# A change to a kernel

A Trainium2 kernel in raw Bass. Each change is traced through the code before it is run; then its result is given, and at the end why.

## The inputs

From the reference program:

~~~python
D_MODEL = 1024
BATCH = 1
SEQ = 512
DEPTH = 1
GRID_W = 64
MLA_HEADS = 8
MLA_NOPE = 64
MLA_ROPE = 32
MLA_V = 64
MLA_QK = MLA_NOPE + MLA_ROPE
Q_LORA = 256
KV_LORA = 128
MLA_WIDTH = MLA_HEADS * MLA_V
ROPE_THETA = 10000.0
Q_BLOCK = 128
NA_HEADS = 8
NA_DH = 64
NA_WIDTH = NA_HEADS * NA_DH
NA_KR_MAX = 8
NA_KC = 16
MIX_WIDTH = MLA_WIDTH + NA_WIDTH
OFF_CQ = 0
OFF_CKV = OFF_CQ + Q_LORA
OFF_KPE = OFF_CKV + KV_LORA
OFF_NA = OFF_KPE + MLA_ROPE
IN_COLS = OFF_NA + 3 * NA_WIDTH
N_GROUPS = 4
EXPERTS_PER_GROUP = 4
N_EXPERTS = N_GROUPS * EXPERTS_PER_GROUP
TOP_K_IN_GROUP = 2
D_EXPERT = 256
EPS = 1e-6
kernel_name = 'hybrid_mla_natten_hiermoe_encoder'
_drawn_inputs = setup_inputs
def setup_inputs(seed: int = 0) -> dict:
    key = jax.random.key(seed)
    ks = jax.random.split(key, 24)
    L, D = DEPTH, D_MODEL
    f32 = jnp.float32
    def nrm(k, shape, scale):
        return jax.random.normal(k, shape, f32) * scale
    def gain(k, shape):
        return 1.0 + 0.05 * jax.random.normal(k, shape, f32)
    return {
        'x': jax.random.normal(ks[0], (BATCH, SEQ, D), f32),
        'g_mix_norm': gain(ks[1], (L, D)),
        'w_in': nrm(ks[2], (L, D, IN_COLS), D ** -0.5),
        'g_q_a': gain(ks[3], (L, Q_LORA)),
        'w_q_b': nrm(ks[4], (L, Q_LORA, MLA_HEADS * MLA_QK), Q_LORA ** -0.5),
        'g_kv_a': gain(ks[5], (L, KV_LORA)),
        'w_kv_b': nrm(ks[6], (L, KV_LORA, MLA_HEADS * (MLA_NOPE + MLA_V)), KV_LORA ** -0.5),
        'g_mla_q': gain(ks[7], (L, MLA_QK)),
        'g_mla_k': gain(ks[8], (L, MLA_QK)),
        'g_na_q': gain(ks[9], (L, NA_DH)),
        'g_na_k': gain(ks[10], (L, NA_DH)),
        'na_rpb': nrm(ks[11], (L, NA_HEADS, 2 * NA_KR_MAX - 1, 2 * NA_KC - 1), 0.1),
        'g_mla_out': gain(ks[12], (L, MLA_WIDTH)),
        'g_na_out': gain(ks[13], (L, NA_WIDTH)),
        'w_out': nrm(ks[14], (L, MIX_WIDTH, D), MIX_WIDTH ** -0.5),
        'g_ffn_norm': gain(ks[15], (L, D)),
        'w_router_group': nrm(ks[16], (L, D, N_GROUPS), D ** -0.5),
        'b_router_group': nrm(ks[17], (L, N_GROUPS), 0.01),
        'w_router_expert': nrm(ks[18], (L, D, N_EXPERTS), D ** -0.5),
        'b_router_expert': nrm(ks[19], (L, N_EXPERTS), 0.01),
        'w_gate': nrm(ks[20], (L, N_EXPERTS, D, D_EXPERT), D ** -0.5),
        'w_up': nrm(ks[21], (L, N_EXPERTS, D, D_EXPERT), D ** -0.5),
        'w_down': nrm(ks[22], (L, N_EXPERTS, D_EXPERT, D), D_EXPERT ** -0.5),
    }
def setup_inputs(seed=0):
    import zlib
    import numpy as np
    out = dict(_drawn_inputs(seed))
    spreads = {}
    factors = {'b_router_group': 16.044, 'b_router_expert': 8.0}
    for name, (base, spread) in spreads.items():
        noise = np.random.default_rng([zlib.crc32(name.encode()), seed]).standard_normal(out[name].shape)
        drawn = base * np.exp(spread * noise) if base else spread * noise
        out[name] = __import__('jax').numpy.asarray(drawn.astype(out[name].dtype))
    for name, factor in factors.items():
        out[name] = (out[name] * factor).astype(out[name].dtype)
    return out
~~~

## The kernel

This version passes the check below. Parts that the changes do not touch are left out, as marked.

~~~python
import math
import numpy as np
import concourse.bass as bass
from concourse import mybir
from contextlib import ExitStack
P = 128
SEQ, D_MODEL = 512, 1024
T = SEQ // P
KD = D_MODEL // P
GRID_W = 64
ROWS = SEQ // GRID_W
TCOLS = GRID_W // T
ROPE_BASE = 10000.0
H = 8
NOPE, ROPE, DV = 64, 32, 64
QK = NOPE + ROPE
Q_LORA, KV_LORA = 256, 128
LAT = Q_LORA + KV_LORA + ROPE
DH = 64
NAW = H * DH
IN_COLS = LAT + 3 * NAW
KR_MAX, KC = 8, 16
RPB_R, RPB_C = 2 * KR_MAX - 1, 2 * KC - 1
RPB_N = H * RPB_R * RPB_C
RPB_PAD = 8
RB_RUN = (ROWS - 1) * RPB_C + 2 * KC
HALF = P // 2
WIN = [(max(P * t - HALF, 0), min(P * t + P + HALF, SEQ)) for t in range(T)]
G, EPG = 4, 4
E = G * EPG
# ... lines 31 to 33 left out
C_MIX, C_LAT, C_OUT, C_FFN = 0, 8, 11, 19
C_QG, C_KG, C_NQ, C_NK = 27, 28, 29, 30
NCOL = 31
# ... lines 37 to 39 left out
CAP, BLK = 96, 32
# ... lines 41 to 44 left out
K_TRI, K_ONE, K_E, K_BASE, K_I = 0, P, 2 * P, 2 * P + E, 2 * P + 2 * E
# ... lines 46 to 49 left out
NK = K_MINE + ITEMS
# ... lines 51 to 53 left out
def build(nc, x, cols_d, rows_d, rope_d, rpb_d, consts_d, w_in_lat, w_in_k, w_in_q, w_in_v, w_qb, w_kvb, w_out, w_r,
# ... lines 55 to 59 left out
    AX = mybir.AxisListType
    ctx = ExitStack()
    with ctx:
        def sem(name):
            return ctx.enter_context(nc.semaphore(name))
# ... lines 65 to 67 left out
        def at(kb, *shape, parts=P):
            n = math.prod(shape)
            a = arena[0:parts, int(kb * KB):int(kb * KB) + n]
            if len(shape) == 2:
                return a.rearrange("p (a b) -> p a b", a=shape[0])
            if len(shape) == 3:
                return a.rearrange("p (a b c) -> p a b c", a=shape[0], b=shape[1])
            return a
# ... lines 76 to 83 left out
        w_v = at(64, KD, NAW)
# ... lines 85 to 95 left out
        naq = at(147, T, NAW)
        nak = at(155, T, NAW)
        nav = at(163, T, NAW)
        v_sb = at(171, T, H * DV)
        rb = at(187, H, 256)
        naqT = at(179, 4, SEQ)
        nakT = at(187, 4, SEQ)
        sq = [at(195, 768), at(198, 768)]
        sq_qk = [at(140, 768), at(143, 768)]
# ... lines 105 to 115 stand in the diff
        w_r_sb = at(88, KD, G + E)
        konst = at(89, NK)
        w_gu = [at(kb, KD, 2 * F) for kb in (16, 48, 120, 32, 64)]
        w_dn = [at(kb, 2, D_MODEL) for kb in (80, 171, 195, 179, 187)]
        xg = [at(154.9375 + 4.015625 * i, ROW) for i in range(3)]
        xT = [at(147, KD, P), at(167, KD, P)]
# ... lines 122 to 143 left out
        cols = sm(NCOL)
# ... lines 145 to 165 left out
        nmax = sm(2, H)
        ssum = sm(2, 2, H)
        rsum = sm(2, 2, H)
        ms_x1 = sm(T)
        rs_x1 = sm(T)
        ms_o = sm(2, T)
        rs_o = sm(2, T)
        bank = [ctx.enter_context(nc.psum_tensor(f"bank{i}", [P, 512], fp32)) for i in range(8)]
        TPB = [bank[0], bank[1]]
        MMB = bank[2:6]
        SB = [bank[2], bank[3]]
        RB = [bank[4], bank[4], bank[4], bank[2]]
        OB = [bank[4], bank[5]]
        KB_OF = [bank[4], bank[4], bank[4], bank[5]]
        GU = [bank[2], bank[3]]
        YR = [[bank[4], bank[5]], [bank[6], bank[7]]]
        YB = [bank[6], bank[7]]
        s_id, s_cols, s_rows, s_rope = sem("identity_in"), sem("cols_in"), sem("rows_in"), sem("rope_in")
        s_x = [sem(f"x_in{t}") for t in range(T)]
        s_win = [sem(f"w_in_in{g}") for g in range(4)]
        s_wlat = sem("w_lat_first_half_in")
        s_wqb, s_wkvb, s_rb = sem("w_qb_in"), sem("w_kvb_in"), sem("rpb_in")
        s_wo = [sem("w_out_latent_half_in"), sem("w_out_na_half_in")]
        s_wr, s_out = sem("w_router_in"), sem("out_stored")
        s_sqx, s_tp = sem("x_squared"), sem("transposed")
        s_tpe = [sem("bank0_read_by_dve"), sem("bank1_read_by_dve")]
        s_tpa = [sem("bank0_read_by_act"), sem("bank1_read_by_act")]
        s_mm, s_mme = sem("projected"), sem("projection_read")
        s_sqr, s_sqf = sem("squares_ready"), sem("squares_read")
        s_latn = sem("latent_normed")
        s_nan = sem("na_normed")
# ... lines 197 to 206 stand in the diff
        s_k, s_zeros, s_zero = sem("constants_in"), sem("zeros_ready"), sem("slots_zeroed")
        s_pick, s_exps, s_sel = sem("tops_ready"), sem("top_exps_ready"), sem("choice_ready")
        s_rank, s_cnt, s_slot = sem("ranks_ready"), sem("ranks_read"), sem("slots_ready")
        s_counted, s_countr = sem("experts_counted"), sem("expert_counts_read")
        s_most, s_extra, s_final = sem("most_ready"), sem("extra_experts_ready"), sem("final_slots_ready")
        s_disp, s_over = sem("rows_dispatched"), sem("overflow_dispatched")
        s_wgu = [sem(f"w_gate_up_in{r}") for r in range(RING)]
        s_wdn = [sem(f"w_down_in{r}") for r in range(RING)]
        s_xg = [sem(f"item_rows_in{r}") for r in range(3)]
        s_tt, s_te = sem("expert_transposed"), sem("expert_transposes_read")
        s_gu, s_sil, s_hid = sem("gate_up_ready"), sem("silu_ready"), sem("hidden_ready")
        s_dn, s_ya, s_yv = sem("down_ready"), sem("y_left_copied"), sem("y_right_copied")
        s_add = [sem(f"y{r}_added_to_out") for r in range(3)]
# ... lines 220 to 240 stand in the diff
            kind, t, h = order[p]
            if kind in ("nap", "p"):
                u = (MU if kind == "nap" else 0) + t * H + h
                return s_PT[u % 2], u // 2 + 1
            act = kind in BY_ACT
            same = [k[0] not in ("nap", "p") and (k[0] in BY_ACT) == act for k in order[p % 2:p + 1:2]]
            return (s_tpa if act else s_tpe)[p % 2], sum(same)
        roots = [("x", t) for t in range(T)] + [("lat", 0)] + [("qk", t) for t in range(T)] + [("nak", 0), ("naq", 0)]
# ... lines 249 to 255 left out
        NAV = product["nav", 0]
# ... lines 257 to 388 left out
        def _(pool):
            n = [0]
            def link(ins):
                n[0] += 1
                ins.then_inc(c_pool, 1)
                pool.wait_ge(c_pool, n[0])
# ... lines 395 to 439 left out
            for kind, off in ((0, HALF // ROWS), (1, 0), (2, 0)):
                nj = bm_n[kind] // ROWS
                v = bm[kind].rearrange("p h (c r) -> p h c r", r=ROWS)
                for lo, hi in ((0, min(nj, RPB_C - off)), (min(nj, RPB_C - off), nj)):
                    if lo < hi:
                        src = bass.AP(tensor=rb.tensor, offset=rb.offset + RB_RUN - 1 - off - lo,
                                      ap=[list(rb.ap[0]), [256, H], [-1, hi - lo], [-RPB_C, ROWS]])
                        link(nc.gpsimd.tensor_copy(v[:, :, lo:hi, :], src))
                a, b = ((0, nj), (0, nj), (0, 8))[kind]
                link(nc.gpsimd.affine_select(out=v[:, :, a:b, :], in_=v[:, :, a:b, :], compare_op=ALU.is_ge,
                                             fill=NEG, base=8 * (a + off) + 7,
                                             pattern=[[0, H], [8, b - a], [0, ROWS]], channel_multiplier=-1))
                a, b = ((16, 24), (0, nj), (0, nj))[kind]
                link(nc.gpsimd.affine_select(out=v[:, :, a:b, :], in_=v[:, :, a:b, :], compare_op=ALU.is_ge,
                                             fill=NEG, base=120 - 8 * (a + off),
# ... lines 455 to 461 stand in the diff
                inverse_root_of(ms_x1[:, t:t + 1], rs_x1[:, t:t + 1])
            def send(t, k, at_slot, rows, done):
                nc.gpsimd.indirect_dma_start(
                    out=x_dram,
                    out_offset=bass.IndirectOffsetOnAxis(ap=at_slot[:, t, k:k + 1], axis=0),
# ... lines 467 to 530 left out
        def _(act):
# ... lines 532 to 536 left out
            def link(ins):
                n[0] += 1
                ins.then_inc(c_act, 1)
                act.wait_ge(c_act, n[0])
# ... lines 541 to 544 left out
            def projection(name, t, dst, width):
                i = product[name, t]
                act.wait_ge(s_root, root["x", t] + 1)
                act.wait_ge(s_mm, i + 1)
                nc.scalar.activation(dst[:, t, :], product_bank(i)[:, 0:width], ACT.Copy,
                                     scale=rs_x[:, t:t + 1]).then_inc(s_mme, 1)
            def queries_keys(t):
# ... lines 552 to 557 left out
                for b in range(2):
                    act.wait_ge(s_mm, i + 3 + b)
                    src = product_bank(i + 2 + b)[:, :].rearrange("p (h c) -> p h c", h=4)
                    nc.scalar.copy(k_sb[:, t, 4 * b:4 * b + 4, 0:NOPE], src[:, :, 0:NOPE]).then_inc(s_mme, 1)
                    nc.scalar.copy(v_sb[:, t, :].rearrange("p (h c) -> p h c", h=H)[:, 4 * b:4 * b + 4, :],
                                   src[:, :, NOPE:]).then_inc(s_mme, 1)
            def qk_turned(t):
                for w, (dst, col) in enumerate(((kT, C_KG), (qT, C_QG))):
                    for b in range(2):
                        p = turn[("k", "q")[w], t, b]
                        act.wait_ge(s_tp, p + 1)
                        nc.scalar.activation(dst[:, 4 * b:4 * b + 4, t * P:(t + 1) * P],
                                             TPB[p % 2][0:QK, :].rearrange("p (a b) -> p a b", a=4), ACT.Copy,
                                             scale=cols[0:QK, col:col + 1]).then_inc(s_tpa[p % 2], 1)
            def na_turned(name, t):
                dst, col = (nakT, C_NK) if name == "nak" else (naqT, C_NQ)
                p = turn[name, t, 0]
                act.wait_ge(s_tp, p + 1)
# ... lines 576 to 585 stand in the diff
                                          accum_out=ms_x1[:, t:t + 1]))
                act.sem_inc(s_x1sq, 1)
            def h2_rows(t):
                act.wait_ge(s_root, root["x1", t] + 1)
                nc.scalar.activation(h2s[t][:, 0:D_MODEL], x_sb[:, t, :], ACT.Copy, scale=rs_x1[:, t:t + 1]).then_inc(s_h2s, 1)
            def top_exps(t):
                act.wait_ge(s_pick, t + 1)
                r = route[:, t, :]
                nc.scalar.activation(r[:, 68:72], r[:, 0:G], ACT.Exp, bias=r[:, 73:74],
                                     accum_out=r[:, 72:73])
                nc.scalar.activation(r[:, 74:75], r[:, 33:34], ACT.Exp, bias=r[:, 75:76]).then_inc(s_exps, 1)
# ... lines 597 to 603 left out
            for t in range(2, T):
                projection("nak", t, nak, NAW)
            qk_turned(0)
            projection("naq", 0, naq, NAW)
            qk_turned(1)
            projection("naq", 1, naq, NAW)
            projection("naq", 2, naq, NAW)
# ... lines 611 to 638 stand in the diff
                if n_ in (H, H + 1):
                    link(nc.scalar.memzero(Pb[n_ % 2][:, 0:HALF]))
# ... lines 641 to 656 stand in the diff
            x1_squares(T - 1)
            h2_rows(T - 1)
            top_exps(T - 1)
            nc.scalar.activation(junk[:, 0:1], junk[:, 0:1], ACT.Silu)
# ... lines 661 to 674 left out
            def left_y(g):
# ... lines 676 to 679 left out
                nc.scalar.activation(y_sb[g % 3][:, 0:512], YR[g % 2][0][:, :], ACT.Copy,
                                     scale=tag_sb[:, g, 0:1]).then_inc(s_ya, 1)
# ... lines 682 to 695 left out
        def _(dve):
            n = [0]
            def link(ins):
                n[0] += 1
                ins.then_inc(c_dve, 1)
                dve.wait_ge(c_dve, n[0])
# ... lines 702 to 705 left out
            def with_gain(dst, key, blocks, col):
                p = turn[key]
                dve.wait_ge(s_tp, p + 1)
                nc.vector.tensor_tensor(dst, TPB[p % 2][:, 0:blocks * P].rearrange("p (a b) -> p a b", a=blocks),
                                        cols[:, col:col + blocks].unsqueeze(2).to_broadcast([P, blocks, P]),
                                        ALU.mult).then_inc(s_tpe[p % 2], 1)
# ... lines 712 to 737 left out
            def na_means(w, t):
                i = 3 * T + w * T + t
                dve.wait_ge(s_sqr, i + 1)
                nc.vector.tensor_reduce(ms_na[:, w, t, :], sq_qk[i % 2][:, 0:NAW].rearrange("p (h d) -> p h d", h=H),
                                        AX.X, ALU.add).then_inc(s_sqf, 1)
                if t == T - 1:
                    dve.wait_ge(s_sqf, i + 1)
                    nc.vector.tensor_scalar(rs_na[:, w], ms_na[:, w], 1.0 / DH, EPS, ALU.mult, ALU.add).then_inc(s_var, 1)
            def na_norm(w, t):
                v = (nak, naq)[w][:, t, :].rearrange("p (h d) -> p h d", h=H)
                dve.wait_ge(s_root, root[("nak", "naq")[w], 0] + 1)
                nc.vector.tensor_tensor(v, v, rs_na[:, w, t, :].unsqueeze(2).to_broadcast([P, H, DH]),
                                        ALU.mult).then_inc(s_nan, 1)
# ... lines 751 to 763 left out
            def qk_norm(t):
# ... lines 765 to 772 left out
                nc.vector.tensor_copy(k_sb[:, t, :, NOPE:QK], kpr[:, t:t + 1, :].to_broadcast([P, H, ROPE]))
                nc.vector.tensor_tensor(k_sb[:, t, :, 0:NOPE], k_sb[:, t, :, 0:NOPE],
                                        rs_qk[:, t, 2, :].unsqueeze(2).to_broadcast([P, H, NOPE]), ALU.mult).then_inc(s_kn, 1)
            def probs_out(key, u, blocks):
                p = turn[key]
                dve.wait_ge(s_tp, p + 1)
                if u >= 2:
                    dve.wait_ge(s_pv[u % 2], u // 2)
# ... lines 781 to 802 stand in the diff
                kind, t, b = key
                half = 1 if kind == "b" else 0
                dve.wait_ge(s_root, root["o" + kind, t] + 1)
                dve.wait_ge(s_y, group[key] + 1)
                xh = x_sb[:, t, b * 512:(b + 1) * 512]
                nc.vector.scalar_tensor_tensor(xh, YB[b][:, :], rs_o[:, half, t:t + 1], xh,
                                               ALU.mult, ALU.add).then_inc(s_x1, 1)
            def logits_out(t):
                r = route[:, t, :]
                gp, _, gm, gi, em, ei = (r[:, 8 * i:8 * i + 8] for i in range(6))
                kept, gf, ef = r[:, 48:64], r[:, 76:77], r[:, 78:80]
# ... lines 814 to 836 left out
            def ranks_out(t):
# ... lines 838 to 843 left out
                for k in range(TOP):
                    link(nc.vector.tensor_tensor_reduce(out=route[:, t, 112:128], in0=chosen(t, k), in1=early, scale=1.0,
                                                        scalar=0.0, op0=ALU.mult, op1=ALU.add,
                                                        accum_out=slot_f[:, 0, t, k:k + 1]))
                nc.vector.tensor_copy(slots[0][:, t, :], slot_f[:, 0, t, :]).then_inc(s_slot, 1)
            def weights_out(t):
                r = route[:, t, :]
                dve.wait_ge(s_exps, t + 1)
                link(nc.vector.tensor_scalar(r[:, 76:77], r[:, 74:75], 1.0, None, ALU.add))
                link(nc.vector.tensor_tensor(r[:, 77:78], r[:, 76:77], r[:, 72:73], ALU.mult))
                link(nc.vector.reciprocal(h2s[t][:, R_W0:R_W0 + 1], r[:, 77:78]))
                nc.vector.tensor_tensor(h2s[t][:, R_W1:R_W1 + 1], h2s[t][:, R_W0:R_W0 + 1], r[:, 74:75], ALU.mult)
                nc.vector.tensor_copy(h2s[t][:, R_E0:R_E0 + 1], route[:, t, 78:79])
                nc.vector.tensor_copy(h2s[t][:, R_TOK:R_TOK + 1], konst[:, K_ROW + t:K_ROW + t + 1]).then_inc(s_wts, 1)
# ... lines 858 to 885 stand in the diff
                t, h = divmod(n, H)
                lo, hi = WIN[t]
                kind = 0 if t == 0 else 2 if t == T - 1 else 1
                dve.wait_ge(s_S, MU + n + 1)
                dve.wait_ge(s_ex, MU + n - 1)
                nc.vector.tensor_tensor_reduce(out=s_bias[n % 2][:, 0:hi - lo], in0=SB[n % 2][:, 0:hi - lo],
                                               in1=bm[kind][:, h, :], scale=-1.0, scalar=3.0e38,
                                               op0=ALU.add, op1=ALU.min,
# ... lines 894 to 908 stand in the diff
                    side_turn(key)
                if s in ROUTER_AT:
                    logits_out(ROUTER_AT[s])
# ... lines 912 to 920 stand in the diff
            ranks_out(2)
            add_projected(("b", T - 1, 1))
            side_turn(("h2", T - 1, 1))
            logits_out(T - 1)
# ... lines 925 to 1023 left out
        def _(pe):
            def transposes(key, blocks):
                p = turn[key]
                if p >= 2:
                    pe.wait_ge(*bank_read(p - 2))
                for b, s in enumerate(blocks):
                    last = nc.tensor.transpose(TPB[p % 2][0:s.shape[-1], b * P:(b + 1) * P], s, ident)
                last.then_inc(s_tp, 1)
            def four(buf, b):
                return [buf[:, (4 * b + j) * P:(4 * b + j + 1) * P] for j in range(4)]
# ... lines 1034 to 1041 left out
            def bank_free(i):
                if i >= NAV + 2:
                    pe.wait_ge(s_mme, mme_after(i - 2))
                elif 4 <= i < NAV:
                    pe.wait_ge(s_mme, mme_after(i - 4))
            def projection_chunk(name, t, k, w, width):
                i = product[name, t]
                last = nc.tensor.matmul(product_bank(i)[:, 0:width], hT[:, k, t * P:(t + 1) * P], w[:, k, :],
                                        start=(k == 0), stop=(k == KD - 1))
                if k == KD - 1:
                    last.then_inc(s_mm, 1)
            def projection(name, t, w, width, ready):
                pe.wait_ge(ready, 16)
                bank_free(product[name, t])
                for k in range(KD):
                    projection_chunk(name, t, k, w, width)
# ... lines 1058 to 1074 left out
            for t in range(T):
                pe.wait_ge(*bank_read(turn["lat", t, 0]))
                i = product["q0", t]
                for lo, hi, w in ((0, 512, "q"), (512, H * QK, "q"), (0, 512, "kv"), (512, H * (NOPE + DV), "kv")):
                    bank_free(i)
                    for k in ((0, 1) if w == "q" else (2,)):
                        rhs = wqb_sb[:, k, lo:hi] if w == "q" else wkvb_sb[:, lo:hi]
                        last = nc.tensor.matmul(product_bank(i)[:, 0:hi - lo], latT[:, k, t * P:(t + 1) * P], rhs,
# ... lines 1083 to 1101 left out
            def scores(u):
                t, h = divmod(u, H)
                if u >= 2:
                    pe.wait_ge(s_ex, u - 1)
                nc.tensor.matmul(SB[u % 2][:, :], qT[:, h, t * P:(t + 1) * P], kT[:, h, :],
                                 start=True, stop=True).then_inc(s_S, 1)
# ... lines 1108 to 1122 stand in the diff
                else:
                    pe.wait_ge(s_mx, MU + 2 * s)
                for n in (2 * s, 2 * s + 1):
                    t, h = divmod(n, H)
                    lo, hi = WIN[t]
# ... lines 1128 to 1157 stand in the diff
            def out_projection(key, part):
                kind, t, b = key
                half = 1 if kind == "b" else 0
# ... lines 1161 to 1173 stand in the diff
                if part == 1:
                    last.then_inc(s_y, 1)
            def router(t, halves=(0, 1)):
                for b in halves:
                    pe.wait_ge(*bank_read(turn["h2", t, b]))
# ... lines 1179 to 1184 stand in the diff
                        last = nc.tensor.matmul(RB[t][:, 0:G + E], h2T[t % 2][:, k, :], w_r_sb[:, k, :],
                                                start=(k == 0), stop=(k == KD - 1))
                if b == 1:
                    last.then_inc(s_lg, 1)
            def ranks(t):
                pe.wait_ge(s_k, 16)
                pe.wait_ge(s_sel, t + 1)
                for i in range(t + 1):
                    last = nc.tensor.matmul(KB_OF[t][:, 32:32 + E], konst[:, K_ONE:K_ONE + P] if i < t else konst[:, K_TRI:K_TRI + P],
                                            sels[:, i, 0:E], start=(i == 0), stop=(i == t))
                last.then_inc(s_rank, 1)
            pe.wait_ge(s_mme, mme_after(NAV - 1))
            for t in range(T):
                for name in ("k", "q"):
# ... lines 1199 to 1249 stand in the diff
            router(T - 1, (0,))
            side_turn(("h2", T - 1, 1))
            router(T - 1, (1,))
            pe.wait_ge(s_sel, T)
            nc.tensor.matmul(KB_OF[T - 1][:, 32:32 + E], konst[:, K_TRI:K_TRI + P], sels[:, T - 1, 0:E],
                             start=False, stop=True).then_inc(s_rank, 1)
            for t in range(T):
                last = nc.tensor.matmul(bank[3][:, 0:E], konst[:, K_ONE:K_ONE + P], sels[:, t, 0:E],
                                        start=(t == 0), stop=(t == T - 1))
            last.then_inc(s_counted, 1)
            for p in (len(order) - 2, len(order) - 1):
                pe.wait_ge(*bank_read(p))
            def x_turns(g):
                into = YR[1] if g == 1 else TPB
                pe.wait_ge(s_xg[g % 3], 16 * (g // 3 + 1))
                for b in range(2):
                    if g >= 2:
                        pe.wait_ge(s_te, turn_x(g - 1 if g > 2 else 0, b) + 1)
                    for i in range(4):
                        k = 4 * b + i
                        last = nc.tensor.transpose(into[b][:, i * P:(i + 1) * P], xg[g % 3][:, k * P:(k + 1) * P], ident)
# ... lines 1271 to 1332 left out
    cols = np.concatenate([
        by_feature(a["g_mix_norm"][0]), by_feature(a["g_q_a"][0]), by_feature(a["g_kv_a"][0]),
        by_feature(a["g_mla_out"][0]), by_feature(a["g_na_out"][0]), by_feature(a["g_ffn_norm"][0]),
        padded(a["g_mla_q"][0][:NOPE]), padded(a["g_mla_k"][0][:NOPE]),
        padded(a["g_na_q"][0], a["g_na_q"][0]), padded(a["g_na_k"][0], a["g_na_k"][0])], axis=1)
# ... lines 1338 to 1353 left out
    konst = np.concatenate([
        np.triu(np.ones((P, P), f32), 1), np.ones((P, P), f32), np.tile(p[:E], (P, 1)),
        np.tile(CAP * p[:E], (P, 1)), np.tile(p[:EXTRA], (P, 1)), np.tile(p[:E] // EPG, (P, 1)), p[:, None] + P * p[:T] - FAR,
        FAR + FAR * np.stack([p[:, None] >= cut, p[:, None] < cut], axis=2).reshape(P, 2 * ITEMS),
        np.full((P, 1), FAR), (P * p[:ITEMS] + p[:, None]) // CAP], axis=1).astype(f32)
# ... lines 1359 to 1380 left out
~~~

## The check

Each version is built for the chip and then run in the instruction-level simulator with its race detector on. The run must end, and the outputs must be finite and agree with the reference within bounds. A version can fail by a data race, a semaphore race, a deadlock, NaN or inf, wrong values, a read of memory that it has not written, or a refusal by the build. The simulator fills memory that was never written with NaN and refuses most reads of bytes that still belong to an earlier tile. The race detector takes semaphore waits and drains, with what follows from them, as order. Queue order serves between TensorE's matmuls and transposes, except in the row-tile case below; on another engine it does not order a compute instruction's write after an earlier compute instruction's read, whatever the distance. It also counts as data races, when nothing orders them, two engines on one PSUM bank and 32-partition quadrant, reads included; two matmuls from different row tiles of one tiling mode into one bank and quadrant; and two Pool instructions in which different Q7 cores both read or both write the same 16 partitions, the cores being counted from each operand's start partition. A wait on an engine's compute instruction covers its earlier compute instructions. Most reads of SBUF or PSUM bytes last written under another tensor's name are refused, padding included.

## Change 1, to the kernel above

~~~diff
--- before.py
+++ after.py
@@ -105,11 +105,10 @@
         Pb = [at(195, 512), at(197, 512)]
         PT = [at(199, 4, P), at(201, 4, P)]
         s_bias = [at(90.5, 256), at(91.5, 256)]
-        o_lat = at(110, T, NAW)
-        o_na = at(155, 2, NAW)
-        mixTA = [at(140, 4, P), at(142, 4, P)]
+        mixTA = [at(110, 4, P), at(112, 4, P), at(114, 4, P), at(140, 4, P)]
         mixTB = at(144, 4, P)
-        scrap = at(144, NAW)
+        osq = [at(116, 4, P), at(142, 4, P)]
+        osum = at(146, P)
         h2s = [at(92.875 + 4.015625 * t, ROW) for t in range(T)]
         h2T = [at(147, KD, P), at(114, KD, P)]
         junk = at(151, D_MODEL)
@@ -197,10 +196,11 @@
         s_qn, s_kn, s_qr = sem("q_normed"), sem("k_normed"), sem("q_rotated")
         s_bm, s_gc = sem("bias_ready"), sem("gains_scaled")
         s_S = sem("scores_ready")
-        s_mx, s_ex = sem("max_ready"), sem("probs_ready")
+        s_mx, s_ex = sem("max_ready"), sem("exps_ready")
+        s_rs, s_ps = sem("row_scale_ready"), sem("probs_ready")
         s_pv = [sem("even_pv_done"), sem("odd_pv_done")]
         s_PT = [sem("even_probsT_ready"), sem("odd_probsT_ready")]
-        s_oe, s_osq = sem("attn_out_read"), sem("attn_out_squared")
+        s_oe, s_osq, s_osum = sem("attn_out_read"), sem("attn_out_squared"), sem("attn_out_squares_summed")
         s_y, s_x1 = sem("out_projected"), sem("out_projection_added")
         s_x1sq, s_h2s, s_lg, s_lgr = sem("x1_squared"), sem("h2_ready"), sem("logits_ready"), sem("logits_read")
         s_var, s_root = sem("variance_ready"), sem("root_ready")
@@ -220,21 +220,22 @@
         s_wts, s_tag = sem("row_tags_ready"), sem("tile_tags_ready")
         c_act, c_dve, c_pool = sem("act_chain"), sem("dve_chain"), sem("pool_chain")
         MU = T * H
-        NA_TURN = {18 + t: ("nak", t, 0) for t in range(T)} | {23 + t: ("naq", t, 0) for t in range(T)}
-        NA_TURN[30] = ("mixa", 0, 0)
-        SIDE_TURNS = {1: [("mixa", 1, 0)], 3: [("mixa", 2, 0)], 5: [("mixb", 0, 0)], 7: [("mixa", 3, 0)],
-                      8: [("mixb", 1, 0)], 9: [("h2", 0, 0), ("h2", 0, 1)], 11: [("h2", 1, 0), ("h2", 1, 1)],
-                      12: [("mixb", 2, 0)], 15: [("h2", 2, 0), ("h2", 2, 1)]}
+        PAIRS = MU // 2
+        SIDE_A = {9: ("nak", 0, 0), 10: ("nak", 2, 0), 11: ("naq", 0, 0), 13: ("naq", 2, 0)}
+        SIDE_B = {4: ("ms", 0, 0), 8: ("ms", 0, 1), 9: ("nak", 1, 0), 10: ("nak", 3, 0), 11: ("naq", 1, 0),
+                  12: ("ms", 0, 2), 13: ("naq", 3, 0)}
+        SIDE_TURNS = {1: [("ms", 0, 3)], 4: [("ms", 1, 0)], 8: [("ms", 1, 1)], 9: [("h2", 0, 0), ("h2", 0, 1)],
+                      11: [("h2", 1, 0), ("h2", 1, 1)], 12: [("ms", 1, 2)], 15: [("h2", 2, 0), ("h2", 2, 1)]}
         order = [("x", t, b) for t in range(T) for b in range(2)]
         order += [("lat", t, 0) for t in range(T)]
         order += [(w, t, b) for t in range(T) for w in ("k", "q") for b in range(2)]
-        for u in range(MU):
-            order += [NA_TURN[u]] if u in NA_TURN else []
-            order += [("p", *divmod(u, H))]
-        for s in range(MU // 2):
+        for s in range(PAIRS):
+            order += [("p", *divmod(2 * s, H))] + ([SIDE_A[s]] if s in SIDE_A else [])
+            order += [("p", *divmod(2 * s + 1, H))] + ([SIDE_B[s]] if s in SIDE_B else [])
+        for s in range(PAIRS):
             order += [("nap", *divmod(2 * s, H)), ("nap", *divmod(2 * s + 1, H))]
             order += SIDE_TURNS.get(s, [])
-        order += [("mixb", T - 1, 0), ("h2", T - 1, 0), ("h2", T - 1, 1)]
+        order += [("ms", 1, T - 1), ("h2", T - 1, 0), ("h2", T - 1, 1)]
         turn = {key: n for n, key in enumerate(order)}
         BY_ACT = ("k", "q", "nak", "naq")
         def bank_read(p):
@@ -455,7 +456,7 @@
                                              pattern=[[0, H], [-8, b - a], [0, ROWS]], channel_multiplier=1))
             pool.sem_inc(s_bm, 1)
             def out_root(half, t):
-                pool.wait_ge(s_osq, half * T + t + 1)
+                pool.wait_ge(*bank_read(turn["ms", half, t]))
                 inverse_root_of(ms_o[:, half, t:t + 1], rs_o[:, half, t:t + 1])
             def x1_root(t):
                 pool.wait_ge(s_x1sq, t + 1)
@@ -576,10 +577,17 @@
                 nc.scalar.activation(dst[:, :, t * P:(t + 1) * P],
                                      TPB[p % 2][:, :].rearrange("p (a b) -> p a b", a=4), ACT.Copy,
                                      scale=cols[:, col:col + 1]).then_inc(s_tpa[p % 2], 1)
+            def scaled(u, probs):
+                t, h = divmod(u % MU, H)
+                act.wait_ge(s_rs, u + 1)
+                nc.scalar.activation(probs, probs, ACT.Copy,
+                                     scale=rsum[:, t % 2, u // MU, h:h + 1]).then_inc(s_ps, 1)
             def out_squares(half, t):
-                act.wait_ge(s_oe, half * T + t + 1)
-                nc.scalar.activation(junk[:, 0:NAW] if half else scrap, o_na[:, t % 2, :] if half else o_lat[:, t, :], ACT.Square,
-                                     scale=NAW ** -0.5, accum_out=ms_o[:, half, t:t + 1]).then_inc(s_osq, 1)
+                for parity in range(2):
+                    act.wait_ge(s_pv[parity], (MU * half + (t + 1) * H) // 2)
+                act.wait_ge(s_osum, half * T + t)
+                nc.scalar.activation(osq[half], OB[t % 2][:, :].rearrange("p (a b) -> p a b", a=4), ACT.Square,
+                                     scale=NAW ** -0.5).then_inc(s_osq, 1)
             def x1_squares(t):
                 act.wait_ge(s_x1, group["b", t, 1] + 1)
                 link(nc.scalar.activation(junk, x_sb[:, t, :], ACT.Square, scale=D_MODEL ** -0.5,
@@ -611,28 +619,35 @@
             qk_turned(2)
             projection("naq", 3, naq, NAW)
             qk_turned(3)
-            for u in range(MU):
+            def exps(u):
                 t, h = divmod(u, H)
                 act.wait_ge(s_mx, u + 1)
                 if u >= 2:
                     act.wait_ge(s_tp, turn[("p", *divmod(u - 2, H))] + 1)
                 nc.scalar.activation(Pb[u % 2], SB[u % 2][:, :], ACT.Exp, bias=nmax[:, u % 2, h:h + 1],
                                      accum_out=ssum[:, t % 2, 0, h:h + 1]).then_inc(s_ex, 1)
-                if h == 0 and t > 0:
-                    projection("nav", t - 1, nav, NAW)
-                if h == 2 and t > 0:
-                    out_squares(0, t - 1)
-                if u - 1 in NA_TURN and NA_TURN[u - 1][0] in BY_ACT:
-                    if u - 1 == 18:
-                        act.wait_ge(s_bm, 1)
-                    na_turned(*NA_TURN[u - 1][:2])
+            for e in range(PAIRS):
+                s = e - 1
+                if s % 4 == 0 and s > 0:
+                    out_squares(0, s // 4 - 1)
+                exps(2 * e)
+                if s == 9:
+                    act.wait_ge(s_bm, 1)
+                if s in SIDE_A:
+                    na_turned(*SIDE_A[s][:2])
+                exps(2 * e + 1)
+                for u in (2 * e, 2 * e + 1):
+                    scaled(u, Pb[u % 2])
+                if s in SIDE_B and SIDE_B[s][0] in BY_ACT:
+                    na_turned(*SIDE_B[s][:2])
+                if s % 4 == 0 and s > 0:
+                    projection("nav", s // 4 - 1, nav, NAW)
             projection("nav", T - 1, nav, NAW)
-            for n_ in range(MU):
+            def na_exps(n_):
                 t, h = divmod(n_, H)
-                u = MU + n_
                 lo, hi = WIN[t]
                 at0 = lo - P * max(t - 1, 0)
-                act.wait_ge(s_mx, u + 1)
+                act.wait_ge(s_mx, MU + n_ + 1)
                 act.wait_ge(s_tp, turn[("nap", *divmod(n_ - 2, H)) if n_ >= 2 else ("p", T - 1, H - 2 + n_)] + 1)
                 if n_ in (0, 1):
                     link(nc.scalar.memzero(Pb[n_][:, P:3 * P].rearrange("p (a b) -> p a b", a=2)[:, :, HALF:]))
@@ -641,16 +656,24 @@
                 nc.scalar.activation(Pb[n_ % 2][:, at0:at0 + hi - lo], s_bias[n_ % 2][:, 0:hi - lo], ACT.Exp,
                                      bias=nmax[:, n_ % 2, h:h + 1], scale=-1.0,
                                      accum_out=ssum[:, t % 2, 1, h:h + 1]).then_inc(s_ex, 1)
-                if n_ == 1:
-                    out_squares(0, T - 1)
-                if h == 2 and t > 0:
-                    out_squares(1, t - 1)
-                if n_ in (17, 23, 31):
-                    x1_squares((17, 23, 31).index(n_))
-                if n_ in (19, 25):
-                    h2_rows((19, 25).index(n_))
-                if n_ in (27, 31):
-                    top_exps((27, 31).index(n_))
+            def na_scaled(n_):
+                lo, hi = WIN[n_ // H]
+                at0 = lo - P * max(n_ // H - 1, 0)
+                scaled(MU + n_, Pb[n_ % 2][:, at0:at0 + hi - lo])
+            for e in range(PAIRS):
+                s = e - 1
+                if s % 4 == 0:
+                    out_squares(1 if s else 0, s // 4 - 1 if s else T - 1)
+                for n_ in (2 * e, 2 * e + 1):
+                    na_exps(n_)
+                for n_ in (2 * e, 2 * e + 1):
+                    na_scaled(n_)
+                if e in (8, 11, 15):
+                    x1_squares((8, 11, 15).index(e))
+                if e in (9, 12):
+                    h2_rows((9, 12).index(e))
+                if e in (13, 15):
+                    top_exps((13, 15).index(e))
             out_squares(1, T - 1)
             h2_rows(2)
             top_exps(2)
@@ -781,22 +804,28 @@
                 nc.vector.tensor_copy(PT[u % 2][:, 0:blocks, :],
                                       TPB[p % 2][:, 0:blocks * P].rearrange("p (a b) -> p a b", a=blocks))\
                     .then_inc(s_PT[u % 2], 1)
-            def attn_out(half, t):
-                units = MU * half + (t + 1) * H
-                dve.wait_ge(s_pv[1], units // 2)
-                dve.wait_ge(s_ex, units)
-                link(nc.vector.reciprocal(rsum[:, t % 2, half, :], ssum[:, t % 2, half, :]))
-                ob = OB[t % 2][:, :].rearrange("p (h d) -> p h d", h=H)
-                kept = o_na[:, t % 2, :] if half else o_lat[:, t, :]
-                nc.vector.tensor_tensor(kept.rearrange("p (h d) -> p h d", h=H), ob,
-                                        rsum[:, t % 2, half, :].unsqueeze(2).to_broadcast([P, H, DV]),
+            def row_scale(u):
+                t, h = divmod(u % MU, H)
+                dve.wait_ge(s_ex, u + 1)
+                nc.vector.reciprocal(rsum[:, t % 2, u // MU, h:h + 1],
+                                     ssum[:, t % 2, u // MU, h:h + 1]).then_inc(s_rs, 1)
+            def mix_out(half, t):
+                for parity in range(2):
+                    dve.wait_ge(s_pv[parity], (MU * half + (t + 1) * H) // 2)
+                col = C_OUT + 4 * half
+                nc.vector.tensor_tensor(mixTB if half else mixTA[t],
+                                        OB[t % 2][:, :].rearrange("p (a b) -> p a b", a=4),
+                                        cols[:, col:col + 4].unsqueeze(2).to_broadcast([P, 4, P]),
                                         ALU.mult).then_inc(s_oe, 1)
+            def squares_sum(half, t):
+                dve.wait_ge(s_osq, half * T + t + 1)
+                nc.vector.tensor_reduce(osum, osq[half].rearrange("p a b -> p b a"), AX.X, ALU.add).then_inc(s_osum, 1)
             def side_turn(key):
                 kind, t, b = key
-                if kind == "mixa":
-                    with_gain(mixTA[t % 2], key, 4, C_OUT)
-                if kind == "mixb":
-                    with_gain(mixTB, key, 4, C_OUT + 4)
+                if kind == "ms":
+                    p = turn[key]
+                    dve.wait_ge(s_tp, p + 1)
+                    nc.vector.tensor_copy(ms_o[:, t, b:b + 1], TPB[p % 2][:, 0:1]).then_inc(s_tpe[p % 2], 1)
                 if kind == "h2":
                     with_gain(h2T[t % 2][:, 4 * b:4 * b + 4, :], key, 4, C_FFN + 4 * b)
             def add_projected(key):
@@ -858,28 +887,39 @@
             for t in range(T):
                 qk_means(t)
                 qk_norm(t)
-            for u in range(MU + 1):
-                if u < MU:
-                    dve.wait_ge(s_S, u + 1)
-                    if u >= 2:
-                        dve.wait_ge(s_ex, u - 1)
-                    nc.vector.tensor_reduce(nmax[:, u % 2, u % H:u % H + 1], SB[u % 2][:, :], AX.X, ALU.max,
-                                            negate=True).then_inc(s_mx, 1)
-                if u > 0:
-                    tt, hh = divmod(u - 1, H)
-                    if hh == 0 and tt > 0:
-                        attn_out(0, tt - 1)
-                    probs_out(("p", tt, hh), u - 1, 4)
-                    if u in (2, 3, 6, 7):
-                        w = u // 6
-                        for t in ((0, 1) if u % 4 == 2 else (2, 3)):
-                            na_means(w, t)
-                    if u in (8, 9, 10, 11):
-                        na_norm(0, u - 8)
-                    if u in (13, 14, 15, 16):
-                        na_norm(1, u - 13)
-                    if u - 1 in NA_TURN and NA_TURN[u - 1][0] == "mixa":
-                        side_turn(NA_TURN[u - 1])
+            for t in range(T):
+                na_means(0, t)
+            def score_max(u):
+                dve.wait_ge(s_S, u + 1)
+                if u >= 2:
+                    dve.wait_ge(s_ex, u - 1)
+                nc.vector.tensor_reduce(nmax[:, u % 2, u % H:u % H + 1], SB[u % 2][:, :], AX.X, ALU.max,
+                                        negate=True).then_inc(s_mx, 1)
+            score_max(0)
+            score_max(1)
+            row_scale(0)
+            row_scale(1)
+            for s in range(PAIRS):
+                if s % 4 == 0 and s > 0:
+                    mix_out(0, s // 4 - 1)
+                for u in (2 * s, 2 * s + 1):
+                    if s + 1 < PAIRS:
+                        score_max(u + 2)
+                    if u % 2 and s + 1 < PAIRS:
+                        row_scale(u + 1)
+                    probs_out(("p", *divmod(u, H)), u, 4)
+                if s + 1 < PAIRS:
+                    row_scale(2 * s + 3)
+                if s % 4 == 0 and s > 0:
+                    squares_sum(0, s // 4 - 1)
+                if s in (1, 2):
+                    for t in (2 * s - 2, 2 * s - 1):
+                        na_means(1, t)
+                if s in (3, 4, 5, 6):
+                    for t in (0, 1) if s % 2 else (2, 3):
+                        na_norm((s - 3) // 2, t)
+                if s in SIDE_B and SIDE_B[s][0] not in BY_ACT:
+                    side_turn(SIDE_B[s])
             dve.wait_ge(s_k, 16)
             dve.wait_ge(s_bm, 1)
             def biased(n):
@@ -894,15 +934,22 @@
                                                accum_out=nmax[:, n % 2, h:h + 1]).then_inc(s_mx, 1)
             biased(0)
             biased(1)
-            attn_out(0, T - 1)
-            for s in range(MU // 2):
-                if s > 0 and s % 4 == 0:
-                    attn_out(1, s // 4 - 1)
+            row_scale(MU)
+            row_scale(MU + 1)
+            for s in range(PAIRS):
+                if s % 4 == 0:
+                    half, t = (1, s // 4 - 1) if s else (0, T - 1)
+                    mix_out(half, t)
                 if 2 * s + 2 < MU:
                     biased(2 * s + 2)
                     biased(2 * s + 3)
                 for n_ in (2 * s, 2 * s + 1):
                     probs_out(("nap", *divmod(n_, H)), MU + n_, 2 if n_ // H in (0, T - 1) else 3)
+                if s % 4 == 0:
+                    squares_sum(half, t)
+                if s + 1 < PAIRS:
+                    row_scale(MU + 2 * s + 2)
+                    row_scale(MU + 2 * s + 3)
                 if s in GROUP_AT:
                     add_projected(GROUP_AT[s])
                 for key in SIDE_TURNS.get(s, []):
@@ -912,9 +959,10 @@
                 if s in RANKS_AT:
                     weights_out(RANKS_AT[s])
                     ranks_out(RANKS_AT[s])
-            attn_out(1, T - 1)
-            side_turn(("mixb", T - 1, 0))
+            mix_out(1, T - 1)
+            squares_sum(1, T - 1)
             logits_out(2)
+            side_turn(("ms", 1, T - 1))
             add_projected(("b", T - 1, 0))
             side_turn(("h2", T - 1, 0))
             weights_out(2)
@@ -1108,15 +1156,24 @@
             def accumulator_free(q):
                 if q >= 2:
                     pe.wait_ge(s_oe, q - 1)
-            def values(u):
-                t, h = divmod(u, H)
-                if h == 0:
+                    pe.wait_ge(s_osq, q - 1)
+            def value_pair(key, s, v, first, blocks):
+                t, pair = divmod(s, H // 2)
+                for j in range(2):
+                    pe.wait_ge(s_PT[j], (0 if key == "p" else PAIRS) + s + 1)
+                for b in range(blocks):
+                    for j in range(2):
+                        h = 2 * pair + j
+                        last = nc.tensor.matmul(OB[t % 2][DV * j:DV * (j + 1), pair * P:(pair + 1) * P],
+                                                v[:, first + b, h * DV:(h + 1) * DV], PT[j][:, b, :],
+                                                start=(b == 0), stop=(b == blocks - 1))
+                        if b == blocks - 1:
+                            last.then_inc(s_pv[j], 1)
+            def values(s):
+                t, pair = divmod(s, H // 2)
+                if pair == 0:
                     accumulator_free(t)
-                pe.wait_ge(s_PT[u % 2], u // 2 + 1)
-                for k in range(T):
-                    last = nc.tensor.matmul(OB[t % 2][:, h * DV:(h + 1) * DV], PT[u % 2][:, k, :],
-                                            v_sb[:, k, h * DV:(h + 1) * DV], start=(k == 0), stop=(k == T - 1))
-                last.then_inc(s_pv[u % 2], 1)
+                value_pair("p", s, v_sb, 0, T)
             def na_pair(s):
                 if s == 0:
                     pe.wait_ge(s_ex, MU)
@@ -1128,30 +1185,26 @@
                     r = HALF * (h % 2)
                     nc.tensor.matmul(SB[n % 2][:, 0:hi - lo], naqT[r:r + DH, h // 2, t * P:(t + 1) * P],
                                      nakT[r:r + DH, h // 2, lo:hi], start=True, stop=True).then_inc(s_S, 1)
-            def na_values(n):
-                t, h = divmod(n, H)
-                if h == 0:
+            def na_values(s):
+                t, pair = divmod(s, H // 2)
+                if pair == 0:
                     accumulator_free(T + t)
                     if t == T - 2:
                         pe.wait_ge(s_mme, mme_after(NAV + T - 1))
-                pe.wait_ge(s_PT[n % 2], (MU + n) // 2 + 1)
-                kt0 = max(t - 1, 0)
-                nb = 2 if t in (0, T - 1) else 3
-                for b in range(nb):
-                    last = nc.tensor.matmul(OB[t % 2][:, h * DV:(h + 1) * DV], PT[n % 2][:, b, :],
-                                            nav[:, kt0 + b, h * DH:(h + 1) * DH],
-                                            start=(b == 0), stop=(b == nb - 1))
-                last.then_inc(s_pv[n % 2], 1)
+                value_pair("nap", s, nav, max(t - 1, 0), 2 if t in (0, T - 1) else 3)
             def side_turn(key):
                 kind, t, b = key
                 if kind in ("nak", "naq"):
                     w = ("nak", "naq").index(kind)
                     pe.wait_ge(s_nan, w * T + t + 1)
                     transposes(key, four((nak, naq)[w][:, t, :], 0))
-                if kind in ("mixa", "mixb"):
-                    half = ("mixa", "mixb").index(kind)
-                    pe.wait_ge(s_oe, half * T + t + 1)
-                    transposes(key, four(o_na[:, t % 2, :] if half else o_lat[:, t, :], 0))
+                if kind == "ms":
+                    p = turn[key]
+                    pe.wait_ge(*bank_read(p - 2))
+                    pe.wait_ge(s_k, 16)
+                    pe.wait_ge(s_osum, t * T + b + 1)
+                    nc.tensor.matmul(TPB[p % 2][:, 0:1], osum, konst[:, K_ONE:K_ONE + 1], start=True,
+                                     stop=True).then_inc(s_tp, 1)
                 if kind == "h2":
                     pe.wait_ge(s_x1, group["b", t, b] + 1)
                     transposes(key, four(x_sb[:, t, :], b))
@@ -1161,13 +1214,13 @@
                 g = group[key]
                 if part == 0:
                     pe.wait_ge(s_wo[half], 16)
-                    pe.wait_ge(*bank_read(turn["mix" + kind, t, 0]))
+                    pe.wait_ge(s_oe, half * T + t + 1)
                     before = [i for i in range(g) if groups[i][2] == b]
                     if before:
                         pe.wait_ge(s_x1, before[-1] + 1)
                     else:
                         pe.wait_ge(s_mme, mme_after(NAV + T - 1))
-                src = mixTB if half else mixTA[t % 2]
+                src = mixTB if half else mixTA[t]
                 for k in (2 * part, 2 * part + 1):
                     last = nc.tensor.matmul(YB[b][:, :], src[:, k, :], w_o[half][:, k, b * 512:(b + 1) * 512],
                                             start=(k == 0), stop=(k == 3))
@@ -1179,6 +1232,7 @@
                     if b == 0 and t == 0:
                         pe.wait_ge(s_wr, 16)
                         pe.wait_ge(s_oe, T + T - 1)
+                        pe.wait_ge(s_osq, T + T - 1)
                     elif b == 0 and t < T - 1:
                         pe.wait_ge(s_cnt, t)
                     for k in range(4 * b, 4 * b + 4):
@@ -1199,51 +1253,66 @@
                     for b in range(2):
                         pe.wait_ge(*bank_read(turn[name, t, b]))
             pe.wait_ge(s_win[3], 16)
+            def nav_chunks(s):
+                for u in (2 * s, 2 * s + 1):
+                    if u % KD == 0:
+                        bank_free(NAV + u // KD)
+                    projection_chunk("nav", u // KD, u % KD, w_v, NAW)
+            def probs_turn(u):
+                pe.wait_ge(s_ps, u + 1)
+                transposes(("p", *divmod(u, H)), [Pb[u % 2][:, k * P:(k + 1) * P] for k in range(T)])
             scores(0)
-            for u in range(MU):
-                if u + 1 < MU:
-                    scores(u + 1)
-                if u % KD == 0:
-                    bank_free(NAV + u // KD)
-                projection_chunk("nav", u // KD, u % KD, w_v, NAW)
-                if u in NA_TURN:
-                    side_turn(NA_TURN[u])
-                pe.wait_ge(s_ex, u + 1)
-                transposes(("p", *divmod(u, H)), [Pb[u % 2][:, k * P:(k + 1) * P] for k in range(T)])
-                if u > 0:
-                    values(u - 1)
-            for t in range(T):
-                for name in ("nak", "naq"):
-                    pe.wait_ge(*bank_read(turn[name, t, 0]))
-            na_pair(0)
-            values(MU - 1)
+            scores(1)
+            for s in range(PAIRS):
+                more = s + 1 < PAIRS
+                if more:
+                    scores(2 * s + 2)
+                else:
+                    nav_chunks(s)
+                probs_turn(2 * s)
+                if s in SIDE_A:
+                    side_turn(SIDE_A[s])
+                if more:
+                    scores(2 * s + 3)
+                probs_turn(2 * s + 1)
+                if more:
+                    nav_chunks(s)
+                if s in SIDE_B:
+                    side_turn(SIDE_B[s])
+                if not more:
+                    for t in range(T):
+                        for name in ("nak", "naq"):
+                            pe.wait_ge(*bank_read(turn[name, t, 0]))
+                    na_pair(0)
+                values(s)
             for s in range(MU // 2):
                 if s + 1 < MU // 2:
                     na_pair(s + 1)
                 if s in GROUP_AT:
                     out_projection(GROUP_AT[s], 0)
                 for n in (2 * s, 2 * s + 1):
-                    pe.wait_ge(s_ex, MU + n + 1)
+                    pe.wait_ge(s_ps, MU + n + 1)
                     blocks = 2 if n // H in (0, T - 1) else 3
                     transposes(("nap", *divmod(n, H)), [Pb[n % 2][:, b * P:(b + 1) * P] for b in range(blocks)])
                 if s in GROUP_AT:
                     out_projection(GROUP_AT[s], 1)
                 for key in SIDE_TURNS.get(s, []):
                     side_turn(key)
-                for n in (2 * s, 2 * s + 1):
-                    na_values(n)
+                na_values(s)
                 if s in ROUTER_AT:
                     router(ROUTER_AT[s])
                 if s in RANKS_AT:
                     ranks(RANKS_AT[s])
-            side_turn(("mixb", T - 1, 0))
             router(2)
-            for part in range(2):
-                out_projection(("b", T - 1, 0), part)
+            out_projection(("b", T - 1, 0), 0)
+            side_turn(("ms", 1, T - 1))
+            out_projection(("b", T - 1, 0), 1)
             out_projection(("b", T - 1, 1), 0)
             ranks(2)
             side_turn(("h2", T - 1, 0))
             out_projection(("b", T - 1, 1), 1)
+            pe.wait_ge(s_oe, 2 * T)
+            pe.wait_ge(s_osq, 2 * T)
             for i in range(T - 1):
                 nc.tensor.matmul(KB_OF[T - 1][:, 32:32 + E], konst[:, K_ONE:K_ONE + P], sels[:, i, 0:E],
                                  start=(i == 0), stop=False)
~~~

### Trace

1. Hunks in order.
 - Buffers: `o_lat`, `o_na` and `scrap` go. `mixTA` becomes four tiles (110, 112, 114, 140), `osq` sits at 116 and 142, `osum` at 146.
 - Semaphores: `s_rs`, `s_ps` and `s_osum` are new.
 - Turn order: `SIDE_A`, `SIDE_B` and `SIDE_TURNS` are rebuilt with "ms" turns on banks 0 and 1.
 - Pool: `out_root` waits on `bank_read` of the "ms" turn.
 - ACT: `scaled` rescales Pb in place; `out_squares` now reads `OB[t % 2]` in PSUM; the loops run per pair.
 - DVE: `row_scale`, `mix_out` (reads `OB[t % 2]`), `squares_sum` and an "ms" copy.
 - PE: `value_pair` writes transposed output into OB halves 0:64 and 64:128; an "ms" matmul with `osum`; pair loops; extra `s_osq` waits before bank 4 or 5 is reused.

2. Arena. `at(kb, ...)` takes float offsets of kb times KB, and a [4,128] fp32 tile is 2 KiB. `mixTB` covers 144 to 146, `osum` 146 to 146.5, and `h2T[0]` starts at 147, so these are disjoint. `mixTA[2]` (114 to 116) and `osq[0]` (116 to 118) lie under `h2T[1]` (114 to 118), first written by the h2 turn of t=1 at s=11. The last reads of `mixTA[2]` hang on `GROUP_AT`, which is left out, so that point stays unsettled.

3. Do the new values matmuls compute the right thing? `v[:, first + b, h * DV:(h + 1) * DV]` is stationary [128,64] and `PT[j][:, b, :]` moving [128,128], so the output is [64,128] at partitions 64j, columns pair*128. Feature (2*pair+j)*64+d lands in block pair, partition j*64+d, which is the layout that `w_o[half][:, k, ...]` expects. The two j groups are open at once in one bank, but on quadrants 0-1 and 2-3; the Trainium skill's PSUM page makes the clear of a first matmul go by bank and written quadrants. Earlier pairs lose only bits, not data, and they are already complete. Both are column tiles of the same full-row contraction, so no row-tile conflict arises.

4. Is the in-place scaling ordered? `exps(u)` increments `s_ex`; `row_scale(u)` waits `s_ex` u+1 and increments `s_rs`; `scaled(u)` waits `s_rs` u+1, so ACT's second pass over Pb follows its first. `probs_turn` waits `s_ps` u+1. The next `exps(u+2)` waits on `s_tp` of turn u. Closed through those four waits.

5. Could PT be overwritten early? Each `value_pair` raises each `s_pv[j]` by one, so pair s leaves it at s+1. `probs_out` for u=10 waits `s_pv[0]` for 5, meaning pairs 0 to 4, whose last reader of PT[0] was u=8. The count fits.

6. Deadlock, first trips. DVE does `score_max(0)`, `score_max(1)`, then `row_scale(0)` needs `s_ex` 1. ACT does exps 0 and 1, then scaled 0 and 1. PE's `scores(2)` needs `s_ex` 1 and `probs_turn(0)` needs `s_ps` 1; both arrive. DVE then does `score_max(2)`, `probs_out(0)`, `score_max(3)`, `row_scale(2)`, the last needing exps(2), which needs `s_mx` 3 and turn 0: present. A trip with both sides, s=9: PE transposes p18, A, p19, B. B waits for A's bank to be read by ACT, which does so after exps(20), needing only `score_max(20)`; DVE has issued it. No cycle is seen.

7. The "ms" turn at s=4: PE waits `s_osum` 1. DVE reaches `squares_sum(0, 0)` after `row_scale(11)`, which needs exps(11), hence `scores(11)` and turn p9, both before the side turn in PE order. `osum` [128,128] against a column of ones gives one sum per token in `TPB[p % 2][:, 0:1]`. It progresses.

8. Now the two new readers of the attention accumulator. On ACT, `out_squares(0, 0)` at e=5 (s=4) waits `s_pv[0]` and `s_pv[1]` for 4 and `s_osum` for 0, then reads `OB[0][:, :]`, which is bank 4, all 128 partitions. On DVE, `mix_out(0, 0)` at s=4 waits `s_pv[0]` and `s_pv[1]` for 4, then reads the same `OB[0][:, :]`. Does anything order the one against the other?

9. Candidate orders.
 - `s_osum` for half*T+t: at t=0 it is 0, met at once; at t=1 it is 1, which covers only the previous tile's sum.
 - `s_oe`, raised by `mix_out`, has waiters on PE only in the printed lines (`accumulator_free`, `out_projection`, `router` and the tail).
 - `s_osq` is awaited by DVE only in `squares_sum`, which comes after `mix_out` in its stream.
 - ACT's next wait for DVE, `s_mx` 11 in exps(10), comes after `out_squares` in ACT's stream.
 - DVE's last wait on ACT before `mix_out` is `s_ex` 10 from `row_scale(9)`, older than `out_squares`.
 - The shared PE increments release both engines and order neither.
 The two reads stand unordered, and the same increments free both.

10. Is read against read a conflict? The Trainium skill's PSUM page says ScalarE and VectorE on one bank and quadrant at once raise a collision, reads against reads included, and the check counts it likewise. The removed code had DVE alone read OB: `attn_out` copied it to SBUF, and ACT squared that copy after `s_oe`. That wait has gone.

11. Remaining places. PE reuse of OB is guarded against both readers by `s_oe` q-1 and `s_osq` q-1. The second half repeats the pairing: ACT squares at e=1, 5, 9, 13 and DVE mixes at s=0, 4, 8, 12, again behind `s_pv` alone. The tail `mix_out(1, T - 1)` against `out_squares(1, T - 1)` has the same gap on bank 5. Operand forms (a strided reduce view, 3-D activation views, fp32 PSUM reads) look legal.

12. Weighing. No printed line refuses the build, and the first loop progresses to s=4. There bank 4 is read by ACT and DVE with no order on any schedule, so a PSUM bank conflict is the expected first failure. The `h2T[1]` overlap is only a possibility and would come later. The forecast is a data race.

Verdict before the run: it fails with a data race (chance of passing: 4 in 100).

### Result

The version failed with a data race.

~~~text
PsumBankConflict: PSUM bank conflict (core 0): DVE READ(bank4) and the earlier Activation READ(bank4) both use PSUM bank 4, partitions 0-31, and nothing orders them: the earlier instruction is Activation instruction #81 and engine DVE is only synchronized with Activation instructions through #78.
Prior Instruction I-1264 : ACT Activation wait:S[attn_out_squares_summed]>=0 out=[dt.float32@arena_set+29696:[[52224, 128], [1, 512]]] in=[dt.float32@bank4_set:[[512, 128], [1, 512]], 0, 0.04419417382415922, 0] func=ActivationFunctionType.Square  update:S[attn_out_squared]++1
Current Instruction I-2195 : DVE TensorTensor wait:S[odd_pv_done]>=4 out=[dt.float32@arena_set+28160:[[52224, 128], [1, 512]]] in=[dt.float32@bank4_set:[[512, 128], [1, 512]], dt.float32@small_set+11:[[980, 128], [1, 4], [0, 128]]] op=AluOpType.mult  update:S[attn_out_read]++1
~~~

## Trying a fix

Steps 8 to 10 already name this fault: ACT I-1264 is `out_squares(0, 0)` and DVE I-2195 is `mix_out(0, 0)`, both reading bank 4. DVE knows Activation only through #78, while the squares are #81. An ACT wait on `s_oe` orders every tile's pair.

~~~diff
--- before.py
+++ after.py
@@ -587,4 +587,5 @@
                     act.wait_ge(s_pv[parity], (MU * half + (t + 1) * H) // 2)
                 act.wait_ge(s_osum, half * T + t)
+                act.wait_ge(s_oe, half * T + t + 1)
                 nc.scalar.activation(osq[half], OB[t % 2][:, :].rearrange("p (a b) -> p a b", a=4), ACT.Square,
                                      scale=NAW ** -0.5).then_inc(s_osq, 1)
~~~

`mix_out` raises `s_oe` once per tile, so the new count orders banks 4 and 5 in both halves and the tail. Before `mix_out` at trip s, DVE needs only exponentials that ACT issued before `out_squares`, so no cycle is seen. `squares_sum` follows `mix_out` and still gets its `s_osq`. The remaining risk is a fault that the early stop hid, in left-out group placement or reused arena bytes. Chance of passing: 80 in 100.

The patched version passed the check.

The run confirms that the wait on `s_oe` cures the fault for every tile, tail included; the patched version was not run on a chip. The forecast's "needs only exponentials" is false: DVE also needs ACT's earlier `scaled` calls, through `s_ps` and PE, and these too precede `out_squares`. A wait of `mix_out` on `s_osq` for `half * T + t + 1` would also order the two reads; that version was not run.

## Why change 1 failed

The deciding rule comes from the check, and the Trainium skill's PSUM page agrees: ScalarE and VectorE reads that overlap in one bank and quadrant raise a collision and mostly return wrong data. Before the change DVE alone read the attention accumulator, and ACT squared the SBUF copy behind `s_oe`. A run on a chip goes wrong when the two overlap; this kernel was not run there.

The trace in hindsight. The forecast was right, by the real cause. Steps 8 to 10 decided it, and they hold.

Two false phrases. Step 6 says that ACT reads A's bank after `exps(20)`, "needing only `score_max(20)`": `exps(20)` also waits `s_tp` of turn p18, and ACT then waits `s_bm` 1 before `na_turned`; the patched version keeps both waits and did not deadlock. Step 11 says "again behind `s_pv` alone". ACT also waits `s_osum` there, for 3, 4, 5 and 6 at e=1, 5, 9 and 13; each covers only the previous tile's sum, so the gap remains.

Step 2 left `mixTA[2]` under `h2T[1]` open because `GROUP_AT` is left out. The patched version keeps that layout, and the simulator raised nothing there. Its pass likewise agrees with steps 3 to 7 on the values layout, in-place scaling, PT reuse and progress.

To carry over. When a change makes a second engine read a PSUM bank directly instead of an SBUF copy, check that the two readers are ordered against each other, by a wait of one on the other or by a chain of waits through other engines. A shared wait on the producing matmul releases both and orders neither, and reads against reads in one bank and quadrant also collide.
